# A change to a kernel

A Trainium2 kernel in Tile. Each change is traced through the code before it is run; then its result is given, and at the end why.

## The inputs

From the reference program:

~~~python
D_MODEL = 1024
BATCH = 1
SEQ = 1024
DEPTH = 1
CHUNK = 64
BAND_CHUNKS = 9
ATTN_HEADS = 8
HEAD_DIM = 64
ATTN_WIDTH = ATTN_HEADS * HEAD_DIM
POOL_WINDOWS = (2, 4, 8, 16)
POOL_GROUPS = len(POOL_WINDOWS)
POOL_WIDTH = D_MODEL // 2
POOL_GROUP_DIM = POOL_WIDTH // POOL_GROUPS
MAX_REL_DIST = 256
N_REL = 2 * MAX_REL_DIST + 1
D_FF = 2816
CONV_WIDTH = 3
N_BRANCH = 2
IN_WIDTH = 3 * ATTN_WIDTH + POOL_WIDTH + N_BRANCH * D_MODEL
EPS = 1e-6
kernel_name = "hybrid_chunk_attn_pool_sandwich"
_drawn_inputs = setup_inputs
def setup_inputs(seed: int = 0) -> dict:
    key = jax.random.key(seed)
    ks = jax.random.split(key, 20)
    f32 = jnp.float32
    def nrm(k, shape, s):
        return jax.random.normal(k, shape, f32) * s
    return {
        "x": jax.random.normal(ks[0], (BATCH, SEQ, D_MODEL), f32),
        "norm_mix_pre": 1.0 + nrm(ks[1], (DEPTH, D_MODEL), 0.05),
        "w_in": nrm(ks[2], (DEPTH, D_MODEL, IN_WIDTH), D_MODEL ** -0.5),
        "b_gate": nrm(ks[3], (DEPTH, N_BRANCH * D_MODEL), 0.01),
        "rel_bias": nrm(ks[4], (DEPTH, ATTN_HEADS, N_REL), 0.1),
        "w_attn_out": nrm(ks[5], (DEPTH, ATTN_WIDTH, D_MODEL), ATTN_WIDTH ** -0.5),
        "w_pool_group": nrm(ks[6], (DEPTH, POOL_GROUPS, POOL_GROUP_DIM, POOL_GROUP_DIM), POOL_GROUP_DIM ** -0.5),
        "pool_scale": 1.0 + nrm(ks[7], (DEPTH, POOL_WIDTH), 0.1),
        "w_pool_out": nrm(ks[8], (DEPTH, POOL_WIDTH, D_MODEL), POOL_WIDTH ** -0.5),
        "w_o": nrm(ks[9], (DEPTH, D_MODEL, D_MODEL), D_MODEL ** -0.5),
        "norm_mix_post": 1.0 + nrm(ks[10], (DEPTH, D_MODEL), 0.05),
        "norm_ffn_pre": 1.0 + nrm(ks[11], (DEPTH, D_MODEL), 0.05),
        "w_up": nrm(ks[12], (DEPTH, D_MODEL, 2 * D_FF), D_MODEL ** -0.5),
        "conv_w": nrm(ks[13], (DEPTH, CONV_WIDTH, 2 * D_FF), CONV_WIDTH ** -0.5),
        "conv_b": nrm(ks[14], (DEPTH, 2 * D_FF), 0.01),
        "w_down": nrm(ks[15], (DEPTH, D_FF, D_MODEL), D_FF ** -0.5),
        "norm_ffn_post": 1.0 + nrm(ks[16], (DEPTH, D_MODEL), 0.05),
    }
def setup_inputs(seed=0):
    import zlib
    import numpy as np
    out = dict(_drawn_inputs(seed))
    spreads = {}
    factors = {'b_gate': 8.0, 'rel_bias': 6.42, 'conv_b': 7.049}
    for name, (base, spread) in spreads.items():
        noise = np.random.default_rng([zlib.crc32(name.encode()), seed]).standard_normal(out[name].shape)
        drawn = base * np.exp(spread * noise) if base else spread * noise
        out[name] = __import__('jax').numpy.asarray(drawn.astype(out[name].dtype))
    for name, factor in factors.items():
        out[name] = (out[name] * factor).astype(out[name].dtype)
    return out
~~~

## The kernel

This version passes the check below. Parts that the changes do not touch are left out, as marked.

~~~python
from contextlib import ExitStack, nullcontext
import numpy as np
import concourse.bass as bass
import concourse.tile as tile
from concourse import mybir
from concourse._compat import with_exitstack
from concourse.masks import make_identity
F32 = mybir.dt.float32
F32R = mybir.dt.float32r
AF = mybir.ActivationFunctionType
ALU = mybir.AluOpType
PSUM = bass.MemoryType.PSUM
DRAM = bass.MemoryType.DRAM
P = 128
S = 1024
D = 1024
H = 8
DH = 64
DFF = 2816
NG = DFF // P
POOL_WINDOWS = (2, 4, 8, 16)
EPS = 1e-6
C_BGATE = 0
C_PSCALE = 16
C_CB = 20
C_CW = 64
C_INV = 196
NCOL = 212
IN_PAIRS = (
# ... lines 30 to 36 left out
def trunk(ctx, tc, xn, xt, w_first, w_in, cols, gain_pre, bias, w_ao, w_pg, w_po, w_o, gains, w_up, w_dn, out):
    nc = tc.nc
    A, V, G = nc.scalar, nc.vector, nc.gpsimd
    def pool(st, name, bufs, **kw):
        if kw.get("space") is not DRAM:
            kw["reuse_waits"] = "tile"
        return st.enter_context(tc.tile_pool(name=name, bufs=bufs, **kw))
    const = pool(ctx, "const", 1)
    rawp = pool(ctx, "rawp", 6)
    wsp = pool(ctx, "wsp", 4)
    dram = ctx.enter_context(tc.tile_pool(name="dram", bufs=1, space=DRAM))
    q_d = dram.tile([4, 2, P, S], F32, name="q_d")
    k_d = dram.tile([4, 2, P, S], F32, name="k_d")
    v_d = dram.tile([4, 2, P, 1024], F32, name="v_d")
    u_d = dram.tile([4, P, S], F32, name="u_d")
    sig_d = dram.tile([16, P, S], F32, name="sig_d")
    tb_d = dram.tile([8, P, S], F32, name="tb_d")
    x1_d = dram.tile([8, P, D], F32, name="x1_d")
    g_d = dram.tile([NG, P, S], F32, name="g_d")
    c1_d = dram.tile([16, P, 512], F32, name="c1_d")
    e_d = dram.tile([2, 3, P, 512], F32, name="e_d")
    cv = const.tile([P, NCOL], F32, name="cv")
    ident = const.tile([P, P], F32, name="ident")
    def raw_tile(name):
        return rawp.tile([P, 2048], F32, tag="raw", name=name)
    def split(hi, lo, src, eng=None):
        r = A.copy(hi, src)
        (eng or V).tensor_tensor(lo, src, hi.bitcast(F32), ALU.subtract)
        return r
    def mm3(ps, wh, wl, xh, xl, start, stop):
        n = len(wh)
        for i in range(n):
            for p, (a, b) in enumerate(((wh, xh), (wh, xl), (wl, xh))):
                nc.tensor.matmul(
                    ps, a[i], b[i],
                    start=start and i == 0 and p == 0,
                    stop=stop and i == n - 1 and p == 2,
                    skip_group_check=True,
                )
    casts = []
    def split_w(src, name, eng=None, place=None):
        if place is not None:
            wt = place()
            wh, wl = wt[:, 0], wt[:, 1]
        else:
            wh = wsp.tile([P, 4, P], F32R, tag="wh", name=f"wh_{name}")
            wl = wsp.tile([P, 4, P], F32R, tag="wl", name=f"wl_{name}")
        casts.append(split(wh, wl, src, eng))
        return wh, wl
    def half_product(raw, X, psp, name, t, tag, evict, ns=1, ws=None, place=None, eng=None):
        w = raw.rearrange("p (f q k c) -> p f q k c", f=2, q=2, k=4)
        acc = [psp.tile([P, 512], F32, tag=tag, name=f"{name}_{f}{t}") for f in range(2)]
        ws = {} if ws is None else ws
        for n in range(ns):
            c = slice(n * 512 // ns, (n + 1) * 512 // ns)
            for i in range(2):
                for f in range(2):
# ... lines 94 to 96 left out
                    th, tl = X[i, t]
                    mm3(acc[f][:, c], [wh[:, k] for k in range(4)], [wl[:, k] for k in range(4)],
                        [th[:, k, c] for k in range(4)], [tl[:, k, c] for k in range(4)], i == 0, i == 1)
        for f in range(2):
            evict(f, t, acc[f], None)
    def operands(tp, q, X=None):
        X = X or {}
        T = {f"B{i + 1}{j + 1}": x for (i, j), x in X.items()}
        def sp(name, src, tag=None, cols=False):
            tag = tag or name
            hi = tp.tile([P, 4, 512], F32R, tag=f"{tag}h", name=f"{name}h")
            lo = tp.tile([P, 4, 512], F32R, tag=f"{tag}l", name=f"{name}l")
            for c in range(2):
                s = (slice(None), slice(None), slice(256 * c, 256 * c + 256)) if cols else (
                    slice(None), slice(2 * c, 2 * c + 2))
                split(hi[s], lo[s], src[s], G if name in () else None)
            T[name] = (hi, lo)
            return hi, lo
        def sub(o, a, b, eng):
            for c in range(2):
                s = slice(2 * c, 2 * c + 2)
                eng.tensor_tensor(o[:, s], a[:, s], b[:, s], ALU.subtract)
        b11, b12, b21, b22 = q[0, 0], q[0, 1], q[1, 0], q[1, 1]
        def quadrant(i, j):
            X[i, j] = sp(f"B{i + 1}{j + 1}", q[i, j], "T4" if (i, j) == (0, 1) else None, True)
        def rest():
            sub(b11, b12, b11, V)
            sp("T1", b11)
            sub(b12, b22, b12, V)
            sub(b11, b22, b11, V)
            sp("T2", b11)
            sp("T3", b12)
            sub(b21, b21, b11, V)
            sp("T4", b21)
            return T
        return X, quadrant, rest
    class Pair:
        def __init__(self, raw, T, psp, tmp, name, evict, np_=6, eng=G):
            self.early, self.seed, self.eng, self.split, self.tags = False, False, eng, {}, "mm"
            self.weights(raw)
            self.T, self.psp, self.tmp, self.name, self.evict, self.np_ = T, psp, tmp, name, evict, np_
        def weights(self, raw):
            if raw is None:
                return
            w = raw.rearrange("p (f q k c) -> p f q k c", f=2, q=2, k=4)
            self.w11, self.w12, self.w21, self.w22 = w[:, 0, 0], w[:, 0, 1], w[:, 1, 0], w[:, 1, 1]
        def st(self, n):
            return self.tmp.tile([P, 4, P], F32, tag="S", name=f"{n}_{self.name}", bufs=4)
        def pt(self, n):
            return self.tmp.tile([P, 512], F32, tag="pp", name=f"{n}_{self.name}", bufs=self.np_)
        def bank(self, n):
            return self.psp.tile([P, 512], F32, tag=n, name=f"{n}_{self.name}")
        def prep(self, n, wsrc):
            self.split[n] = split_w(wsrc, f"{n}_{self.name}")
        def prod(self, ps, wsrc, tn, start, n):
            if n not in self.split:
                self.prep(n, wsrc)
            wh, wl = self.split.pop(n)
            th, tl = self.T[tn]
            mm3(ps, [wh[:, i] for i in range(4)], [wl[:, i] for i in range(4)],
                [th[:, i] for i in range(4)], [tl[:, i] for i in range(4)], start, True)
        def first(self):
            self.s1 = self.st("s1")
            self.eng.tensor_tensor(self.s1, self.w21, self.w22, ALU.add)
        def sums(self):
            self.s2, self.s4, self.s3 = self.st("s2"), self.st("s4"), self.st("s3")
            self.eng.tensor_tensor(self.s2, self.s1, self.w11, ALU.subtract)
            self.eng.tensor_tensor(self.s4, self.w12, self.s2, ALU.subtract)
            self.eng.tensor_tensor(self.s3, self.w11, self.w21, ALU.subtract)
        def p5(self):
            self.Y = self.bank("Y")
            self.c5 = self.pt("p5")
            self.prod(self.Y, self.s1, "T1", True, "5")
            if self.early and not self.seed:
                V.tensor_tensor(self.c5, self.Y, self.c1, ALU.add)
            else:
                A.copy(self.c5, self.Y)
        def begin(self, w, c1):
            self.early, self.c1 = True, c1
            if w is None:
                return
            w = w.rearrange("p (q k c) -> p q k c", q=2, k=4)
            self.w11, self.w12 = w[:, 0], w[:, 1]
        def p1(self):
            if self.early:
                self.X = self.bank(self.tags[0])
            else:
                self.X = self.bank("X")
                self.c1 = self.pt("p1")
            self.prod(self.X, self.w11, "B11", True, "1")
            A.copy(self.c1, self.X)
        def p2(self):
            Z = self.bank(self.tags[1] if self.early else "Z")
            self.prod(Z, self.w12, "B21", True, "2")
            self.evict(0, 0, Z, self.c1)
        def p6(self):
            self.u2 = self.pt("u2")
            if self.early:
                self.X = self.bank("X")
            if self.seed:
                A.copy(self.X, self.c1)
            self.prod(self.X, self.s2, "T2", self.early and not self.seed, "6")
            if self.early and not self.seed:
                V.tensor_tensor(self.u2, self.X, self.c1, ALU.add)
            else:
                A.copy(self.u2, self.X)
        def p3(self):
            self.prod(self.Y, self.s4, "B22", False, "3")
            self.evict(0, 1, self.Y, self.u2)
        def p7(self, last):
            self.prod(self.X, self.s3, "T3", False, "7")
            if last:
                self.c7 = self.pt("p7")
                A.copy(self.c7, self.X)
            self.evict(1, 1, self.X, self.c5)
        def p4(self, last):
            X, c = (self.bank("Z"), self.c7) if last else (self.X, self.c1 if self.early and not self.seed else None)
            self.prod(X, self.w22, "T4", last, "4")
            self.evict(1, 0, X, c)
    def run_pair(pair, after, hooks=(), begun=False):
        hooks = dict(hooks)
        def hook(n):
            if n in hooks:
                hooks[n]()
# ... lines 221 to 236 left out
    eps = const.tile([P, 1], F32, name="eps")
    G.memset(eps, EPS)
    def rstd_of(r, ssq, tmp, n, off=eps):
        v = tmp.tile([P, n], F32, tag="rs_v", name="rs_v")
        s = tmp.tile([P, n], F32, tag="rs_s", name="rs_s")
        a = tmp.tile([P, n], F32, tag="rs_a", name="rs_a")
# ... lines 243 to 246 left out
            V.scalar_tensor_tensor(a, r, r, v, ALU.mult, ALU.mult)
        else:
            V.tensor_tensor(a, r, r, ALU.mult)
            V.tensor_tensor(a, a, v, ALU.mult)
        V.tensor_scalar(a, a, -0.5, 1.5, ALU.mult, ALU.add)
        V.tensor_tensor(r, r, a, ALU.mult)
        return root
    def transpose_to(q, src, t, ps_tile, ev="AA"):
        js = slice((t % 4) * P, (t % 4) * P + P)
        for i in range(2):
            ps = ps_tile()
            for b in range(4):
                c = (4 * i + b) * P
                nc.tensor.transpose(ps[:, b * P:(b + 1) * P], src[:, c:c + P], ident)
            (A.copy if ev[i] == "A" else V.tensor_copy)(
                q[i, t // 4][:, :, js], ps.rearrange("p (k n) -> p k n", k=4))
    class Halves:
        def __init__(self, *parts):
            self.parts = parts
        def __getitem__(self, at):
            return self.parts[at[1] // 2][:, at[1] % 2]
    mx = [[], []]
    heads, last = {}, {}
    hdp = ExitStack()
    hd = pool(hdp, "heads", 1)
    def load_head(h):
        m, e = h // 2, h % 2
        qk = hd.tile([P, 2, S], F32R, tag=f"qk{e}", name=f"qk{h}")
        kl = hd.tile([P, S], F32R, tag=f"kl{e}", name=f"kl{h}")
        bt = hd.tile([P, 640], F32, tag=f"bt{e}", name=f"bt{h}")
        qs, kh = qk[:, 0], qk[:, 1]
        nc.sync.dma_start(qs.bitcast(F32), q_d[m].rearrange("i (r e) n -> (i r) e n", e=2)[:, e])
        ks = k_d[m].rearrange("i (r e) n -> (i r) e n", e=2)[:, e]
        nc.sync.dma_start(kh.bitcast(F32), ks)
        nc.sync.dma_start(kl[0:64].bitcast(F32), ks[64:128])
        nc.sync.dma_start(kl[64:128].bitcast(F32), ks[0:64])
        last["load"] = nc.sync.dma_start(bt, bias[h])
        heads[h] = qs, kh, kl, bt
    with ExitStack() as ph:
        Tp = pool(ph, "Tp1", 1)
        tmp = pool(ph, "tmp1", 2)
        psp = pool(ph, "ps1", 2, space=PSUM)
        raws = {}
        def load_win(pi):
            raws[pi] = raw_tile(f"win{pi}")
            nc.sync.dma_start(raws[pi], w_in[pi])
        def half_tile(name):
            return tmp.tile([P, 512], F32, tag="pp", bufs=6, name=name)
        def out_tile(f, dt=F32):
            return tmp.tile([P, 512], dt, tag="hl", name=f)
        def two(tag, name):
            return [Tp.tile([P, 4, 512], F32R, tag=tag + x, name=name + x) for x in "hl"]
        XR = [(hd.tile([P, 4, 512], F32R, tag=f"qk{i}", name=f"XRh{i}"),
               Halves(*[hd.tile([P, 2, 512], F32R, tag=f"{x}{i}", name=f"XRl{i}{x}") for x in ("kl", "bt")]))
              for i in range(2)]
        xts = []
        for n, tag in enumerate(("T1h", "T1l", "T2h", "T2l")):
            x2 = Tp.tile([P, 2, D], F32, tag=tag, name=f"x{n}")
            xts += [x2[:, 0], x2[:, 1]]
        sq = Tp.tile([P, D], F32, tag="B22h", name="sq")
        Tp.tile([P, D], F32, tag="B22l", name="b22l")
        wr = [raw_tile(f"wfirst{i}").rearrange("p (k n) -> p k n", k=4) for i in range(2)]
        q = {(i, j): raw_tile(f"xq{i}{j}").rearrange("p (k n) -> p k n", k=4)
             for j in range(2) for i in range(2)}
        for tag in "mYXZ":
            psp.tile([P, 512], F32, tag=tag, name=f"bank{tag}")
        gn = const.tile([P, 8], F32, name="gn")
        A.dma_start(gn, gain_pre)
        NP = len(IN_PAIRS)
        w12 = {}
        def load_w12(n):
            w12[n] = tmp.tile([P, 1024], F32, tag="o", bufs=4, name=f"w12_{n}")
            nc.sync.dma_start(w12[n], w_in[n][:, :1024])
        for c in (slice(0, 1), slice(1, 2), slice(2, 4)):
            nc.sync.dma_start(q[0, 0][:, c], xt[0, 0][:, c])
            nc.sync.dma_start(wr[0][:, c], w_first[0][:, c])
        for c in (slice(0, 2), slice(2, 4)):
            nc.sync.dma_start(q[1, 0][:, c], xt[1, 0][:, c])
            nc.sync.dma_start(wr[1][:, c], w_first[1][:, c])
        load_w12(4)
        for n in range(4):
            nc.sync.dma_start(xts[n], xn[n])
        nc.sync.dma_start(cv, cols)
        load_w12(5)
        nc.sync.dma_start(q[0, 1], xt[0, 1])
        load_w12(6)
        for n in range(4, 8):
            nc.sync.dma_start(xts[n], xn[n])
        load_w12(7)
        nc.sync.dma_start(q[1, 1], xt[1, 1])
        warm = const.tile([P, 1], F32, name="warm")
        G.memset(warm, 1.0)
        A.activation(warm, warm, AF.Sqrt)
        make_identity(nc, ident)
        def gain(i, k):
            return gn[:, 4 * i + k:4 * i + k + 1]
        def split_raw(i, k):
            hi, lo = XR[i]
            A.activation(hi[:, k], q[i, 0][:, k], AF.Identity, scale=gain(i, k))
            V.scalar_tensor_tensor(lo[:, k], q[i, 0][:, k], gain(i, k), hi[:, k].bitcast(F32),
                                   ALU.mult, ALU.subtract)
        def products(acc, i, k):
            place = None if i else lambda: Tp.tile([P, 2, 4, P], F32R, tag=("T3h", "T3l", "T4h", "T4l")[k], name="w0s")
            wh, wl = split_w(wr[i][:, k].rearrange("p (b c) -> p b c", b=4), f"first{i}{k}", None, place)
            th, tl = XR[i]
            for p, (w, x) in enumerate(((wh, th), (wh, tl), (wl, th))):
                for b in range(4):
                    nc.tensor.matmul(acc[b], w[:, b], x[:, k], start=k == p == 0,
                                     stop=k == 3 and p == 2, skip_group_check=True)
        ssq = tmp.tile([P, 8], F32, tag="ssq", name="ssq", bufs=1)
        rst = tmp.tile([P, 8], F32, tag="rst", name="rst", bufs=1)
        Rb = {}
        def scales(j):
            s = slice(4 * j, 4 * j + 4)
            for t in range(4 * j, 4 * j + 4):
                A.activation(sq, xts[t], AF.Square, accum_out=ssq[:, t:t + 1])
            return rstd_of(rst[:, s], ssq[:, s], tmp, 4)
        def spread(j):
            bc = tmp.tile([P, 4, P], F32, tag="S", name=f"bc{j}", bufs=4)
            V.tensor_copy(bc, rst[:, 4 * j:4 * j + 4].unsqueeze(2).to_broadcast([P, 4, P]))
            ps = psp.tile([P, 512], F32, tag="mX"[j == 0], name=f"rps{j}")
            for t in range(4):
                nc.tensor.transpose(ps[:, t * P:(t + 1) * P], bc[:, t], ident)
            Rb[j] = out_tile(f"R{j}") if j else tmp.tile([P, 512], F32, name="R0", bufs=1)
            A.copy(Rb[j], ps)
        def normalise(i, j):
            for k in range(4):
                x = q[i, j][:, k]
                V.scalar_tensor_tensor(x, x, gain(i, k), Rb[j], ALU.mult, ALU.mult)
        T = {"B11": XR[0], "B21": XR[1]}
        def operand(name, src):
            hi, lo = T[name] = two(name, name)
            for c in range(2):
                s = slice(2 * c, 2 * c + 2)
                split(hi[:, s], lo[:, s], src[:, s])
        def sub(o, a, b):
            for c in range(2):
                s = slice(2 * c, 2 * c + 2)
                V.tensor_tensor(o[:, s], a[:, s], b[:, s], ALU.subtract)
        def store_split(dst, src, eng, scale=None):
            d = tmp.tile([P, 2, 512], F32R, tag="o", bufs=4, name="hl")
            hi, lo = d[:, 0], d[:, 1]
            if scale is None:
                split(hi, lo, src)
            else:
                A.activation(hi, src, AF.Copy, scale=scale)
                V.scalar_tensor_tensor(lo, src, scale, hi.bitcast(F32), ALU.mult, ALU.subtract)
            eng.dma_start(dst.rearrange("a p n -> p a n"), d.bitcast(F32))
        vds = []
        def put(fb, f, t, d, src):
# ... lines 397 to 411 left out
        def evict_in(fb):
            def evict(f, t, ps, add):
                d = half_tile(f"d{fb[f]}_{t}")
                if add is not None:
                    V.tensor_tensor(d, ps, add, ALU.add)
                elif fb[f] < 16:
                    A.copy(d, ps)
                if (f, t, fb) == (1, 1, IN_PAIRS[-4]):
                    A.activation(warm, d[:, :1], AF.Exp, scale=0.0)
                put(fb, f, t, d, ps if add is None else d)
            return evict
        def values():
            for b, t, d in vds:
                pv = psp.tile([P, 512], F32, tag="m", name="vps")
                for i in range(4):
                    nc.tensor.transpose(pv[:, i * P:(i + 1) * P], d[:, i * P:(i + 1) * P], ident)
                pv = pv.rearrange("p (k h d) -> p k h d", k=4, h=2)
                vt = tmp.tile([P, 4, 2, 2, DH], F32R, tag="o", bufs=4, name="vt")
                split(vt[:, :, :, 0, :], vt[:, :, :, 1, :], pv)
                nc.sync.dma_start(v_d[b - 8, t], vt.bitcast(F32).rearrange("p k h a d -> p (k h a d)"))
            vds.clear()
        def pooled_load(m):
            u = tmp.tile([P, S], F32, tag="o", name=f"u{m}", bufs=4)
            nc.sync.dma_start(u, u_d[m])
            return u
        def pooled_path(m, u):
            w = POOL_WINDOWS[m]
            src = u
            step = 1
            while step < w:
                dst = tmp.tile([P, S], F32, tag="o", bufs=4, name=f"pl{m}_{step}")
                V.tensor_copy(dst[:, :step], src[:, :step])
                V.tensor_tensor(dst[:, step:], src[:, step:], src[:, :S - step], ALU.add)
                src = dst
                step *= 2
            e = w - 1
            V.tensor_tensor(src[:, :e], src[:, :e], cv[:, C_INV:C_INV + e], ALU.mult)
            V.tensor_tensor(src[:, :e], src[:, :e], u[:, :e], ALU.subtract)
            V.scalar_tensor_tensor(src[:, e:], src[:, e:], 1.0 / w, u[:, e:], ALU.mult, ALU.subtract)
            hi = tmp.tile([P, S], F32R, tag="o", bufs=4, name=f"pdh{m}")
            lo = tmp.tile([P, S], F32R, tag="o", bufs=4, name=f"pdl{m}")
            split(hi, lo, src)
            return m, hi, lo
        def pooled_out(m, hi, lo):
            wg = tmp.tile([P, P], F32, tag="S", bufs=4, name=f"wg{m}")
            nc.sync.dma_start(wg, w_pg[m])
            wgh = out_tile(f"wgh{m}", F32R)[:, :P]
            wgl = out_tile(f"wgl{m}", F32R)[:, :P]
            split(wgh, wgl, wg)
            for j in range(2):
                s = slice(512 * j, 512 * j + 512)
                ps = psp.tile([P, 512], F32, tag="m", name=f"mxp{m}")
                mm3(ps, [wgh], [wgl], [hi[:, s]], [lo[:, s]], True, True)
                mo = half_tile(f"mo{m}")
                A.activation(mo, ps, AF.Identity, scale=cv[:, C_PSCALE + m:C_PSCALE + m + 1])
                split(*(mx[x][m // 2][:, m % 2, s] for x in range(2)), mo)
        first_yb = []
        def split_yb(m):
            wr = tmp.tile([P, 4, P], F32, tag="S", name=f"wr_yb{m}", bufs=4)
            (G if m else nc.sync).dma_start(wr, w_po[m])
            first_yb.append(split_w(wr, f"yb{m}", V))
        pairs = []
        def begin(n):
            p = Pair(None, T, psp, tmp, f"i{n}", None, 6, V if n < 3 else G)
            p.begin(w12.get(n), half_tile(f"c1_{n}"))
            p.seed = True
            p.tags = ("XY", "YZ", "XZ", "Ym")[n - 4 if n < 6 else 2 + n % 2]
            def evict(f, t, ps, add):
                d = half_tile(f"d{IN_PAIRS[n][0]}_0")
                V.tensor_tensor(d, ps, add, ALU.add)
                V.tensor_tensor(d, d, Rb[0], ALU.mult)
                put(IN_PAIRS[n], 0, 0, d, d)
            p.evict = evict
            pairs.append(p)
            return p
        def keep_p1(n):
            A.dma_start(c1_d[n], pairs[n].c1)
        def turn(n):
            p = pairs[n]
            p.weights(raws[n])
            p.c1 = tmp.tile([P, 512], F32, tag="c1", name=f"c1b_{n}", bufs=1)
            nc.sync.dma_start(p.c1, c1_d[n])
            V.tensor_tensor(p.c1, p.c1, Rb[0], ALU.mult)
            p.evict = evict_in(IN_PAIRS[n])
            return p
        acc = [[psp.tile([P, 512], F32, tag=tag, name=f"first{i}{b}") for b, tag in enumerate(t)]
               for i, t in enumerate(("XXYY", "ZZmm"))]
        with tc.manual_schedule(engines={nc.scalar.engine}):
            for i in range(2):
                for k in range(4):
                    split_raw(i, k)
                    products(acc[i], i, k)
            for n in range(4):
                A.copy(begin(n).c1, acc[0][n])
            begin(4)
            pairs[4].prep("1", pairs[4].w11)
            pairs[4].prep("2", pairs[4].w12)
            for n in range(4):
                keep_p1(n)
            scales(0)
        pairs[4].p1()
        keep_p1(4)
        spread(0)
        pairs[4].p2()
        for n in range(4):
            pairs[n].evict(0, 0, acc[1][n], pairs[n].c1)
        load_win(0)
        load_win(1)
        extra = {
            5: (lambda: normalise(0, 0), lambda: scales(1)),
            6: (lambda: spread(1), lambda: normalise(0, 1)),
            7: (lambda: sub(q[0, 0], q[0, 1], q[0, 0]),),
            8: (lambda: operand("T1", q[0, 0]), lambda: normalise(1, 1)),
            9: (lambda: sub(q[0, 0], q[1, 1], q[0, 0]),),
            10: (lambda: operand("T2", q[0, 0]),),
            11: (lambda: operand("B22", q[1, 1]),),
            12: (lambda: normalise(1, 0), lambda: sub(q[0, 1], q[1, 1], q[0, 1])),
            13: (lambda: operand("T3", q[0, 1]),),
            14: (lambda: sub(q[1, 0], q[1, 0], q[0, 0]),),
        }
        for n in range(5, NP):
            if n + 3 < NP:
                load_w12(n + 3)
            p = begin(n)
            with tc.high_priority():
                p.prep("1", p.w11)
            p.p1()
            keep_p1(n)
            with tc.high_priority():
                p.prep("2", p.w12)
            p.p2()
            values()
            for x in extra.get(n, ()):
                x()
        values()
        pair, nxt, third = turn(0), turn(1), pairs[2]
        pair.first()
        pair.sums()
        with tc.high_priority():
            pair.prep("5", pair.s1)
            pair.prep("6", pair.s2)
        pair.p5()
        nxt.first()
        with tc.high_priority():
            nxt.prep("5", nxt.s1)
        pair.prep("3", pair.s4)
        nxt.p5()
        pair.prep("7", pair.s3)
        pair.p6()
        nxt.sums()
        pair.p3()
        operand("T4", q[1, 0])
        nxt.p6()
        nxt.prep("3", nxt.s4)
        nxt.p3()
        pair.p7(False)
        load_win(2)
        load_win(3)
        turn(2)
        third.first()
        nxt.p7(False)
        third.sums()
        pair.p4(False)
        third.p5()
        nxt.p4(False)
        pair, pd = third, None
        for pi in range(2, NP):
            fb = IN_PAIRS[pi]
            for n in (pi + 1, pi + 2):
                if n < NP and n not in raws and (pi < 9 or n == pi + 1):
                    load_win(n)
            if pi in (7, 11):
                for x in range(2):
                    mx[x].append(rawp.tile([P, 2, S], F32R, tag="raw", name=f"mx{x}{pi}"))
            m = {6: 0, 8: 1, 10: 2, 12: 3}.get(pi)
            u = None if m is None else pooled_load(m)
            after = turn(pi + 1) if pi + 1 < NP else None
            run_pair(pair, after,
                     {"p6": lambda: split_yb(0), "p7": lambda: split_yb(1)} if after is None else (), True)
            pair = after
            values()
            if pd is not None:
                pooled_out(*pd)
            pd = None if u is None else pooled_path(m, u)
        load_head(0)
        load_head(1)
    atp = ExitStack()
    ap_ = pool(atp, "atp", 1, side="right")
    ath = ap_.tile([P, 4, S], F32R, name="ath")
    atl = ap_.tile([P, 4, S], F32R, name="atl")
    wrp = pool(atp, "wrp", 2, side="right")
    def load_block(wsrc, m, name):
        wr = wrp.tile([P, 4, P], F32, tag="wr", name=f"wr_{name}{m}")
        nc.sync.dma_start(wr, wsrc[m])
        return wr
    def out_block(wr, m, xh, xl, ps_tile, name, eng=None):
        wh, wl = split_w(wr, f"{name}{m}", eng)
        r = []
        for j in range(2):
            s = slice(512 * j, 512 * j + 512)
            ps = ps_tile(s)
            mm3(ps, [wh[:, i] for i in range(4)], [wl[:, i] for i in range(4)],
                [xh[:, i, s] for i in range(4)], [xl[:, i, s] for i in range(4)], True, True)
            r.append((s, ps))
        return r
    yas = {}
    def load_ya(m):
        st = wrp.tile([P, 2, S], F32, tag="ya", name=f"ya{m}", bufs=3)
        nc.sync.dma_start(st[:, 0], sig_d[m])
        nc.sync.dma_start(st[:, 1], tb_d[m])
        yas[m] = st[:, 0], st[:, 1], load_block(w_ao, m, "ya")
    with ExitStack() as ph:
# ... lines 624 to 628 left out
        psf.tile([P, 512], F32, tag="f", name="bankf")
        def load_pair(m):
            vv = rawp.tile([P, 8, 2, 2, DH], F32R, tag="raw", name=f"vv{m}")
            nc.sync.dma_start(vv.bitcast(F32).rearrange("p (t k) h a d -> p t (k h a d)", t=2),
                              v_d[m].rearrange("t p n -> p t n"))
            vvs[m] = vv
        def load_wy(m):
            wys[m] = atn.tile([P, 4, P], F32, tag="wy", name=f"wr_yb{m}")
            nc.sync.dma_start(wys[m], w_po[m])
        def load_yb(m):
            if 2 < m < 8:
                load_wy(m)
            sg = atn.tile([P, S], F32, tag="sg", name=f"sgb{m}")
            nc.sync.dma_start(sg, sig_d[8 + m])
            ybs[m] = sg
        def scores(h, J):
            qs, kh, kl, bt = heads[h]
            pes = []
            for a in range(2):
# ... lines 648 to 650 left out
                pst = psS.tile([P, 1024], F32, tag="s", name="pst")
# ... lines 652 to 667 left out
                sm = atn.tile([P, 640], F32, tag="sm", name="sm", bufs=3)
                so = sm.rearrange("p (c n) -> p c n", c=2) if n == 640 else sm[:, :n]
                st = atn.tile([P, 4], F32, tag="st", name="st", bufs=6)
                V.tensor_tensor_reduce(so, sv, bv, -1.0, 3e38, ALU.add, ALU.min, st[:, 0:1])
                pe = atn.tile([P, 640], F32, tag="pe", name="pe", bufs=6)
# ... lines 673 to 678 left out
        def transposed(J, pes):
# ... lines 680 to 689 left out
            for runs in banks:
                tp = psT.tile([P, 512], F32, tag="t", name="tp")
# ... lines 692 to 706 left out
        def values_of(h, J):
            m, e = h // 2, h % 2
            vv = vvs[m]
            if J % 2 == 0:
                avs[h] = psf.tile([P, 512], F32, tag="f", name="f")
# ... lines 712 to 724 left out
            sm2 = atn.tile([P, 512], F32, tag="sm2", name="sm2")
# ... lines 726 to 729 left out
        def yb_units():
            for m in range(8):
                sg = ybs[m]
                wh, wl = first_yb[m] if m < 2 else split_w(wys[m], f"yb{m}", V)
                for j in range(2):
                    s = slice(512 * j, 512 * j + 512)
                    ps = psf.tile([P, 512], F32, tag="f" if m == 0 and j else "yb", name="ybp")
                    for i in (0, 2):
# ... lines 738 to 747 left out
                        yield
        with tc.high_priority():
            load_yb(0)
            pend = {0: scores(0, 0)}
# ... lines 752 to 754 left out
        PT = []
        for i in range(2):
            pth = atn.tile([P, 6, 256], F32R, name=f"pth{i}", bufs=1)
            ptl = atn.tile([P, 6, 256], F32R, name=f"ptl{i}", bufs=1)
# ... lines 759 to 763 left out
        NU = [2, 2, 0, 1, 0, 1, 1, 2] + [0, 1, 1, 2] * 5 + [0, 1, 1, 1, 1, 1]
        steps = [(h, J) for h in range(H) for J in range(4)]
        for i in range(len(steps) + 2):
            if 0 < i < len(steps):
                h, J = steps[i]
                if J == 0 and 0 < h < 7:
                    load_head(h + 1)
                    if h % 2:
                        with tc.issue_after(last["load"].ins):
                            load_pair(h // 2 + 1)
                pend[i] = scores(h, J)
            if i == 1:
                with tc.issue_after(last["pst"].ins):
                    for _ in range(NU[i]):
                        next(units)
            if 1 <= i <= len(steps):
                transposed(steps[i - 1][1], pend.pop(i - 1))
            if i == 0:
                with tc.issue_after(last["pst"].ins):
                    for _ in range(NU[i]):
                        next(units)
# ... lines 785 to 798 left out
    mix = [[[(mp if j else home).tile([P, 4, 512], F32R, tag=f"m{i + 1}{x}", name=f"mix{j}{i}{x}")
# ... lines 800 to 802 left out
    def load_wo(k2):
        raw = raw_tile(f"wo{k2}")
        nc.sync.dma_start(raw.rearrange("p (k n) -> p k n", k=2),
                          w_o[2 * k2:2 * k2 + 2].rearrange("k p n -> p k n"))
        return raw
    def split_wo(raw, wop, eng=None):
        for k in range(2):
            hi = wop.tile([P, D], F32R, tag="woh", name="woh")
            lo = wop.tile([P, D], F32R, tag="wol", name="wol")
            split(hi, lo, raw[:, k * D:(k + 1) * D], eng)
            wo.append((hi, lo))
    with ExitStack() as ph:
        psy = pool(ph, "psy", 2, space=PSUM)
        wraw = []
        for m in range(8):
# ... lines 818 to 822 left out
            y = psy.tile([P, S], F32, tag="y", name="y")
            out_block(wr, m, ath, atl, lambda s: y[:, s], "ya", G if m else V)
            for s in (slice(0, S),) if m < 7 else (slice(0, 512), slice(512, S)):
                V.tensor_tensor(sg[:, s], y[:, s], sg[:, s], ALU.mult)
# ... lines 827 to 838 left out
    def load_wup(g):
        raws[g] = raw_tile(f"wup{g}")
        nc.sync.dma_start(raws[g], w_up[g])
# ... lines 842 to 845 left out
    with ExitStack() as ph:
# ... lines 847 to 849 left out
        gp = tmp.tile([P, D], F32, name="gp", bufs=1)
        gf = tmp.tile([P, D], F32, name="gf", bufs=1)
# ... lines 852 to 854 left out
        def load_x(t):
            xts[t] = tmp.tile([P, D], F32, tag="xt", name=f"xt{t}", bufs=3)
            nc.sync.dma_start(xts[t], xn[t])
        pss = []
        def norms(t, xt, ps):
            st = tmp.tile([P, 4], F32, tag="st4", name=f"st{t}")
            x1 = tmp.tile([P, D], F32, tag="x1", name=f"x1_{t}", bufs=1)
            tg = tmp.tile([P, D], F32, tag="tg", name=f"tg{t}", bufs=1)
            A.activation(x1, ps, AF.Square, accum_out=st[:, 0:1])
            V.tensor_tensor(tg, ps, gp, ALU.mult)
            rstd_of(st[:, 1:2], st[:, 0:1], tmp, 1)
            V.scalar_tensor_tensor(x1, tg, st[:, 1:2], xt, ALU.mult, ALU.add)
            (nc.sync if t < 7 else G).dma_start(x1_d[t], x1)
            A.activation(xt, x1, AF.Square, accum_out=st[:, 2:3])
            V.tensor_tensor(tg, x1, gf, ALU.mult)
            rstd_of(st[:, 3:4], st[:, 2:3], tmp, 1)
            V.tensor_scalar(xt, tg, st[:, 3:4], None, ALU.mult)
        def turn(t):
            transpose_to(q, xts[t], t, lambda: pst4.tile([P, 512], F32, tag="tp4", name="tp4"))
        X = {}
        def first(i):
            hi = home.tile([P, 4, 512], F32R, tag=f"m{i + 1}h", name=f"B{i + 1}1h")
            lo = home.tile([P, 4, 512], F32R, tag=f"m{i + 1}l", name=f"B{i + 1}1l")
            for c in range(4):
                split(hi[:, c], lo[:, c], q[i, 0][:, c])
            X[i, 0] = (hi, lo)
# ... lines 881 to 884 left out
        for t in range(8):
            if 0 < t < 7:
                load_x(t + 1)
            xt = xts[t]
            ps = psw.tile([P, D], F32, tag="wo", name=f"wops{t}")
            mh, ml = mix[t // 4]
# ... lines 891 to 903 left out
            pss.append(ps)
        with tc.high_priority():
            norms(7, xts[7], pss[7])
        turn(6)
        ups = [Pair(raws[g], Tu, psu, None, f"u{g}", None, 4, V) for g in range(2)]
        Tu["B11"], Tu["B21"] = X[0, 0], X[1, 0]
        for n, w, b in (("1", ups[0].w11, "B11"), ("2", ups[0].w12, "B21")):
            acc0.append(ups[0].bank("m"))
            ups[0].prod(acc0[-1], w, b, True, n)
        turn(7)
    mixp.close()
    KH = NG // 2
    CH = (range(0, 4), range(4, 8), range(8, KH))
# ... lines 917 to 931 left out
    def split_a(src, n):
        hi, lo = split_w(src.rearrange("p (k c) -> p k c", k=4), n)
        return hi.rearrange("p k c -> p (k c)"), lo.rearrange("p k c -> p (k c)")
    with ExitStack() as ph:
        tmp = pool(ph, "tmp5", 2)
        Tp = pool(ph, "Tp5", 1)
        psp = pool(ph, "ps5", 2, space=PSUM)
        hus, hcs, added = {}, {}, {}
        def new_hu(g):
            hus[g] = [tmp.tile([P, S], F32, tag="hu", name=f"hu{g}_{f}", bufs=4) for f in range(2)]
        def evict_up(g):
            def evict(f, t, ps, add):
                if g not in hus:
                    new_hu(g)
                d = hus[g][f][:, 512 * t:512 + 512 * t]
                with tc.high_priority() if (f, t) == (1, 1) else nullcontext():
                    if add is None:
                        A.copy(d, ps)
                    else:
                        added[f, t] = V.tensor_tensor(d, ps, add, ALU.add)
            return evict
        def pair_up(g):
            return Pair(raws[g], Tu, psp, tmp, f"u{g}", evict_up(g), 4, V if g == 5 else G)
        def operand(name, src):
            hi, lo = Tu[name] = [Tp.tile([P, 4, 512], F32R, tag=name + x, name=name + x) for x in "hl"]
            for c in range(2):
                s = slice(2 * c, 2 * c + 2)
                split(hi[:, s], lo[:, s], src[:, s])
        def sub(o, a, b):
            for c in range(2):
                s = slice(2 * c, 2 * c + 2)
                V.tensor_tensor(o[:, s], a[:, s], b[:, s], ALU.subtract)
        def ahead(g):
            p = Pair(None, Tu, psu, tmp, f"u{g}", None, 4)
            w = Tp.tile([P, 1024], F32, tag=("T3h", "T3l", "T4h")[g - 2], name=f"w12_{g}")
            nc.sync.dma_start(w, w_up[g][:, :1024])
            p.begin(w, p.pt("p1"))
            def evict(f, t, ps, add):
                d = p.pt("p2")
                V.tensor_tensor(d, ps, add, ALU.add)
                nc.sync.dma_start(e_d[0, g - 2], d)
            def first():
                p.p1()
                nc.sync.dma_start(e_d[1, g - 2], p.c1)
            def prep(n):
                with tc.high_priority():
                    p.prep(n, p.w11 if n == "1" else p.w12)
            p.evict, p.first_product, p.early_prep, p.seed = evict, first, prep, True
            return p
        def turn_of(p, g):
            new_hu(g)
            nc.sync.dma_start(hus[g][0][:, :512], e_d[0, g - 2])
            p.evict = evict_up(g)
        def conv(g, f):
            b = g + NG * f
            hu = hus[g][f]
            c = hcs[g, f] = tmp.tile([P, S], F32, tag="hc", name=f"hc{g}_{f}", bufs=3)
            A.activation(c, hu, AF.Identity, scale=cv[:, C_CW + 88 + b:C_CW + 89 + b],
                         bias=cv[:, C_CB + b:C_CB + b + 1])
            for i in range(2):
                n = 2 - i
                w = C_CW + 44 * i + b
                V.scalar_tensor_tensor(c[:, n:], hu[:, :S - n], cv[:, w:w + 1], c[:, n:],
                                       ALU.mult, ALU.add)
        def gate(g):
            val, gt = hcs[g, 0], hcs[g, 1]
            A.activation(gt, gt, AF.Gelu_apprx_tanh)
            V.tensor_tensor(val, val, gt, ALU.mult)
            (G if g >= NG - 2 else nc.sync).dma_start(g_d[g], val)
        seq = [0, 1, 5, 2, 6, 3, 7, 4] + list(range(8, NG))
        for at, g in enumerate(seq):
# ... lines 1003 to 1010 left out
            if g == 0:
                new_hu(0)
                new_hu(1)
                for i, p in enumerate(ups):
                    p.early, p.tmp, p.c1, p.evict = True, tmp, hus[i][1][:, :512], evict_up(i)
                p0, p1 = ups
                A.copy(p0.c1, acc0[0])
                p0.evict(0, 0, acc0[1], p0.c1)
                es = {g: ahead(g) for g in (2, 3, 4)}
                e2, e3, e4 = es[2], es[3], es[4]
                p1.prep("1", p1.w11)
                p1.prep("2", p1.w12)
                p1.p1()
                e2.early_prep("1")
                ready = casts[-1].ins
                p1.p2()
                e2.early_prep("2")
                sub(q[0, 0], q[0, 1], q[0, 0])
                e2.first_product()
                e3.early_prep("1")
                with tc.issue_after(ready):
                    operand("T1", q[0, 0])
                e2.p2()
                e3.early_prep("2")
                p0.first()
                sub(q[0, 0], q[1, 1], q[0, 0])
                e3.first_product()
                e4.early_prep("1")
# ... lines 1039 to 1053 left out
                p1.prep("5", p1.s1)
                sub(q[0, 1], q[1, 1], q[0, 1])
                p0.p3()
                p0.prep("7", p0.s3)
# ... lines 1058 to 1061 left out
                p1.p6()
                sub(q[1, 0], q[1, 0], q[0, 0])
                p1.prep("3", p1.s4)
                p1.p3()
# ... lines 1066 to 1070 left out
                for i, p in enumerate((e2, e3, e4)):
                    p.c1 = c1s[:, i]
                pair = pair_up(5)
                pair.first()
# ... lines 1075 to 1081 left out
            elif g != 1:
# ... lines 1083 to 1093 left out
                def early(at=at, prev=prev):
                    if at == 2:
                        gate(0)
                        conv(prev, 0)
                    conv(prev, 1)
                def late(at=at, g=g, pair=pair):
                    with tc.issue_after(added[1, 1].ins) if at < 5 else nullcontext():
                        conv(g, 0)
                run_pair(pair, after, {"p1": early, "p6": lambda prev=prev: gate(prev), "p7": late}, begun)
                pair = after
            if g == NG - 1:
                with tc.high_priority():
                    pre = [(split_a(blk["a11"][k], f"p1a{k}"), split_a(blk["b11"][k], f"p1b{k}")) for k in range(2)]
                conv(g, 1)
                gate(g)
    upp.close()
    with ExitStack() as ph:
# ... lines 1111 to 1113 left out
        def place(shape, dt, tag, name=None):
            return dn.tile(shape, dt, tag=tag, name=name or tag)
# ... lines 1116 to 1119 left out
        for n in ("b11_2", "b21_0", "a12_0", "a12_1", "b21_1", "b21_2", "a21_0", "b22_0", "b12_0", "a12_2",
                  "a21_1", "b22_1", "b12_1", "a21_2", "b22_2", "b12_2", "a22_0", "a22_1", "a22_2"):
            load_chunk(n[:3], int(n[-1]), places.get(n))
        a11, a12, a21, a22 = (blk[n] for n in ("a11", "a12", "a21", "a22"))
        b11, b12, b21, b22 = (blk[n] for n in ("b11", "b12", "b21", "b22"))
        p1 = dn.tile([P, 4, 512], F32, name="p1")
        p7 = dn.tile([P, 4, 512], F32, name="p7")
        X = [psd.tile([P, 512], F32, name=f"X{t}") for t in range(4)]
        Y = [psd.tile([P, 512], F32, name=f"Y{t}") for t in range(4)]
        def split_b(src, n):
            hi = ring.tile([P, 512], F32R, tag="bh", name=f"bh_{n}")
            lo = ring.tile([P, 512], F32R, tag="bl", name=f"bl_{n}")
            split(hi, lo, src)
            return hi, lo
        def prod_t(ps, t, oa, ob, start, stop):
            tk = slice(t * P, t * P + P)
            mm3(ps[t], [o[0][:, tk] for o in oa], [o[1][:, tk] for o in oa],
                [o[0] for o in ob], [o[1] for o in ob], start, stop)
        def prod(ps, a, b, n, start, sums=(), ks=range(KH)):
            for k in ks:
                for eng, o, x, y, op in sums:
                    eng.tensor_tensor(o[k], x[k], y[k], op)
                with tc.high_priority() if k < 2 and n != "p1" else nullcontext():
                    oa, ob = split_a(a[k], f"{n}a{k}"), split_b(b[k], f"{n}b{k}")
                for t in range(4):
                    prod_t(ps, t, [oa], [ob], start and k == 0, k == KH - 1)
        SUB, ADD = ALU.subtract, ALU.add
        with tc.high_priority():
            for k in range(2):
                for t in range(4):
# ... lines 1150 to 1193 left out
        def stat(tt, c, src):
            if tt not in st:
                st[tt] = ring.tile([P, 4], F32, tag="st6", name=f"st6_{tt}", bufs=8)
            A.activation(sq, src, AF.Square, accum_out=st[tt][:, c:c + 1])
            if c == 0:
                V.tensor_scalar(st[tt][:, 2:3], st[tt][:, 0:1], 1.0 / D, EPS, ALU.mult, ALU.add)
        def finish(tt, o):
            s = st[tt]
            rstd_of(s[:, 3:4], s[:, 1:2], ring, 1, s[:, 2:3])
            for c in range(2):
                V.scalar_tensor_tensor(o[c], o[c], s[:, 3:4], x1s[tt][:, h[c]], ALU.mult, ALU.add)
                nc.sync.dma_start(out[tt][:, h[c]], o[c])
# ... lines 1206 to 1222 left out
def _layout(inp):
# ... lines 1224 to 1226 left out
    r["xn"] = x.reshape(8, P, D)
    r["xt"] = x.reshape(2, 512, 2, 4, P).transpose(2, 0, 4, 3, 1)
    def pairs(w, pr):
        nb = w.shape[1] // P
        w = w.reshape(2, 4, P, nb, P)
        w = w[:, :, :, np.array(pr)]
        return w.transpose(3, 2, 4, 0, 1, 5).reshape(len(pr), P, 2048)
# ... lines 1234 to 1236 left out
    r["w_first"] = w_in.reshape(2, 4, P, -1, P)[:, :, :, np.array(IN_PAIRS[:4])[:, 0]].transpose(
        0, 2, 1, 3, 4).reshape(2, P, 4, 512)
    r["w_in"] = pairs(w_in, IN_PAIRS)
    inv = np.broadcast_to((1.0 / np.arange(1, 17)).astype(np.float32)[:, None], (16, P))
    cw = a["conv_w"][0].reshape(3 * 44, P)
# ... lines 1242 to 1248 left out
    def blocks(w):
        return w.reshape(4, P, 8, P).transpose(2, 1, 0, 3)
# ... lines 1251 to 1254 left out
    r["gains"] = np.concatenate([a["norm_mix_pre"], a["norm_mix_post"], a["norm_ffn_pre"], a["norm_ffn_post"]], 0)
    r["w_up"] = pairs(a["w_up"][0], [(i, NG + i) for i in range(NG)])
    r["w_dn"] = a["w_down"][0].reshape(NG, P, D)
    return {k: np.ascontiguousarray(v) for k, v in r.items()}
def kernel(**inputs):
# ... lines 1260 to 1263 left out
    for name, a in _layout(inputs).items():
        arrays[f"in_{name}"] = a
        args.append(nc.dram_tensor(f"in_{name}", a.shape, mybir.dt.from_np(a.dtype),
                                   kind="ExternalInput").ap())
    args.append(nc.dram_tensor("out_0_dram", (8, P, D), F32, kind="ExternalOutput").ap())
    with tile.TileContext(nc) as tc:
        trunk(tc, *args)
    r = run_bass_kernel_spmd(nc, [arrays], core_ids=[0])
    return r.results[0]["out_0_dram"].reshape(1, S, D)
~~~

## The check

Each version is built for the chip and then run in the instruction-level simulator with its race detector on. The run must end, and the outputs must be finite and agree with the reference within bounds. A version can fail by a data race, a semaphore race, a deadlock, NaN or inf, wrong values, a read of memory that it has not written, or a refusal by the build. The simulator fills memory that was never written with NaN and refuses most reads of bytes that still belong to an earlier tile. Tile gives a tile its slot at its first write; tiles of one tag take their slots in the order in which the code first writes them, while other ready work may be reordered; a deadlock over slots is found when the kernel is built.

## Change 1, to the kernel above

~~~diff
--- before.py
+++ after.py
@@ -304,7 +304,7 @@
             x2 = Tp.tile([P, 2, D], F32, tag=tag, name=f"x{n}")
             xts += [x2[:, 0], x2[:, 1]]
         sq = Tp.tile([P, D], F32, tag="B22h", name="sq")
-        Tp.tile([P, D], F32, tag="B22l", name="b22l")
+        c1_4 = Tp.tile([P, 4, 512], F32, tag="B22l", name="c1_4")
         wr = [raw_tile(f"wfirst{i}").rearrange("p (k n) -> p k n", k=4) for i in range(2)]
         q = {(i, j): raw_tile(f"xq{i}{j}").rearrange("p (k n) -> p k n", k=4)
              for j in range(2) for i in range(2)}
@@ -328,12 +328,11 @@
             nc.sync.dma_start(xts[n], xn[n])
         nc.sync.dma_start(cv, cols)
         load_w12(5)
-        nc.sync.dma_start(q[0, 1], xt[0, 1])
-        load_w12(6)
         for n in range(4, 8):
             nc.sync.dma_start(xts[n], xn[n])
+        load_w12(6)
         load_w12(7)
-        nc.sync.dma_start(q[1, 1], xt[1, 1])
+        nc.sync.dma_start(q[0, 1], xt[0, 1])
         warm = const.tile([P, 1], F32, name="warm")
         G.memset(warm, 1.0)
         A.activation(warm, warm, AF.Sqrt)
@@ -473,7 +472,7 @@
         pairs = []
         def begin(n):
             p = Pair(None, T, psp, tmp, f"i{n}", None, 6, V if n < 3 else G)
-            p.begin(w12.get(n), half_tile(f"c1_{n}"))
+            p.begin(w12.get(n), half_tile(f"c1_{n}") if n > 3 else c1_4[:, n])
             p.seed = True
             p.tags = ("XY", "YZ", "XZ", "Ym")[n - 4 if n < 6 else 2 + n % 2]
             def evict(f, t, ps, add):
@@ -513,25 +512,29 @@
         keep_p1(4)
         spread(0)
         pairs[4].p2()
-        for n in range(4):
-            pairs[n].evict(0, 0, acc[1][n], pairs[n].c1)
-        load_win(0)
-        load_win(1)
+        def first_results():
+            for n in range(4):
+                pairs[n].evict(0, 0, acc[1][n], pairs[n].c1)
+        def roots():
+            with tc.issue_after(scales(1).ins):
+                first_results()
         extra = {
-            5: (lambda: normalise(0, 0), lambda: scales(1)),
+            5: (roots, lambda: normalise(0, 0)),
             6: (lambda: spread(1), lambda: normalise(0, 1)),
             7: (lambda: sub(q[0, 0], q[0, 1], q[0, 0]),),
             8: (lambda: operand("T1", q[0, 0]), lambda: normalise(1, 1)),
             9: (lambda: sub(q[0, 0], q[1, 1], q[0, 0]),),
             10: (lambda: operand("T2", q[0, 0]),),
             11: (lambda: operand("B22", q[1, 1]),),
-            12: (lambda: normalise(1, 0), lambda: sub(q[0, 1], q[1, 1], q[0, 1])),
+            12: (lambda: load_win(0), lambda: load_win(1), lambda: normalise(1, 0), lambda: sub(q[0, 1], q[1, 1], q[0, 1])),
             13: (lambda: operand("T3", q[0, 1]),),
             14: (lambda: sub(q[1, 0], q[1, 0], q[0, 0]),),
         }
         for n in range(5, NP):
             if n + 3 < NP:
                 load_w12(n + 3)
+            if n == 6:
+                nc.sync.dma_start(q[1, 1], xt[1, 1])
             p = begin(n)
             with tc.high_priority():
                 p.prep("1", p.w11)
@@ -540,7 +543,8 @@
             with tc.high_priority():
                 p.prep("2", p.w12)
             p.p2()
-            values()
+            if n == 8:
+                values()
             for x in extra.get(n, ()):
                 x()
         values()
~~~

### Trace

1. The diff, hunk by hunk.
 - Hunk 1: the placeholder for tag `B22l` in `Tp` becomes a used tile `c1_4`, `[P, 4, 512]` F32, 8192 bytes a partition.
 - Hunk 2: on the sync queue, `xts[4..7]` now load before `w12_6` and `w12_7`; `q[0, 1]` loads after them, and the `q[1, 1]` load leaves this place.
 - Hunk 3: `begin(n)` takes `c1_4[:, n]` for n = 0..3, in place of a `pp` tile.
 - Hunk 4: the four evictions of `acc[1]` move from before the loop into `extra[5]`, inside `tc.issue_after(scales(1).ins)`. `load_win(0)` and `load_win(1)` move to `extra[12]`. The `q[1, 1]` load moves to n == 6.
 - Hunk 5: inside the loop `values()` runs only at n == 8.

2. Is `c1_4` safe? The tag `B22l` has one slot. `operand("B22", q[1, 1])` writes two F32R tiles `[P, 4, 512]`, also 8192 bytes each, so the tag does not need a larger slot for `c1_4`. The writers are `A.copy(begin(n).c1, acc[0][n])` for n = 0..3. The readers are `keep_p1(n)`, a DMA to `c1_d[n]`, and the eviction's `V.tensor_tensor(d, ps, add, ALU.add)`. The next owner of the slot is written at n = 11, and it waits for the release, which depends on every reader. The slice `c1_4[:, n]` is `[P, 512]`, as the old tile was. ScalarE reads PSUM and writes SBUF, which is legal. This closes.

3. Are the moved loads in place before their readers? `q[0, 1]` is first read by `normalise(0, 1)` at n = 6; its DMA is traced before the loop. `q[1, 1]` is first read by `normalise(1, 1)` at n = 8; its DMA is traced at n = 6. The gate `load_w12(n + 3)` still finds `w12[6]` and `w12[7]` filled before `begin(6)` and `begin(7)`. Every read has a tracked writer.

4. Raw slots: tag `raw` has 6. Its tiles are wfirst0, wfirst1, xq00, xq10, xq01, xq11, then win0 and win1. The write of xq11 (n = 6) still comes before win0 (n = 12), so the tag order is unchanged. At n = 12 both wfirst tiles have long been read by the first products. `turn(0)` reads `raws[0]` after the loop, when it exists. `n not in raws` in the later loop sees 0 to 3 as before.

5. PSUM, in numbers. `psp` has bufs = 2 and tags m, Y, X, Z, which makes 8 banks. The line `for i, t in enumerate(("XXYY", "ZZmm"))` gives acc[0] = X, X, Y, Y and acc[1] = Z, Z, m, m. All eight banks are taken.
 - The four `A.copy(begin(n).c1, acc[0][n])` free X, X, Y, Y.
 - Pair 4: `("XY", "YZ", "XZ", "Ym")[n - 4 if n < 6 else 2 + n % 2]` has index 0, "XY". Its p1 takes an X, `spread(0)` takes an X (`"mX"[True]`), and its p2 takes a Y. All are available.
 - Pair 5: index 1, "YZ". Its p1 takes a Y. Its p2 runs `Z = self.bank(self.tags[1] ...)`, a third tile of tag Z.

6. Who frees a Z slot for pair 5? Both slots belong to acc[1][0] and acc[1][1]. Their only readers are `pairs[0].evict` and `pairs[1].evict`. Before the change these were traced ahead of the loop. After it they are in `roots`, called by `for x in extra.get(n, ())` after `p.p2()` of the same n = 5. So the p2 product of pair 5 depends on the release of acc[1][0], whose reader is traced later.

7. Could the reader simply be scheduled early? Other ready work may be reordered, and the VectorE eviction needs only acc[1][0], `c1_4[:, 0]` and its output `d`. That output is `half_tile(f"d{IN_PAIRS[n][0]}_0")`, tag `pp` of `tmp`. Tiles of one tag take their first writes in code order. The `pp` order is now: c1 of pair 4, d of pair 4, c1 of pair 5, d of pair 5, then the d tiles of pairs 0, 1, 2, 3. The `d` of pair 5 is written by the eviction inside its p2, from the new Z tile.

8. The chain follows:
 - the p2 matmul of pair 5 needs a Z slot, hence the evictions of acc[1][0] or acc[1][1];
 - each of those first-writes a `pp` tile, which comes after pair 5's `d` in tag order;
 - pair 5's `d` is read out of the result of pair 5's p2.
 This closes on itself. Free `pp` slots do not help, since the order within the tag is what blocks. It does not depend on timing.

9. Did the earlier version have this loop? There the `pp` order was c1 of pairs 0..3, c1 of pair 4, d of pair 4, d of pairs 0..3, c1 of pair 5, d of pair 5. The evictions of acc[1] needed only `Rb[0]` for their second operation and slots freed by pair 4's `d` and by c1 tiles. Both Z slots were free before pair 5's p2. No loop there.

10. Does `issue_after` add more? `scales(1)` returns `root` from `rstd_of`, whose deciding lines are partly left out. The block adds edges only for instructions on that instruction's engine, and `scales(1)` reads `xts` and `sq`, not Z. It is harmless to the finding either way.

11. Held `values()` inputs: `put` and `IN_PAIRS` are left out, so which pairs append to `vds` is not visible. At t = 0 at most four value blocks (8..11) can exist. Four held `d` tiles plus one c1 and one d fill 6 slots, so this alone would not clearly block. Later `values()` calls take tag m, which pairs 7 and on also share; nothing there precedes the loop of step 8.

12. Weighing: the `c1_4` reuse, the DMA order and the raw slots hold. The delayed evictions leave both Z banks occupied while pair 5 asks for one, and the `pp` order forbids the only instructions that would free them. The forecast is a deadlock over slots, found when the kernel is built. What remains uncertain is only how strictly the order within `pp` is applied.

Verdict before the run: it deadlocks (chance of passing: 16 in 100).

### Result

The version deadlocked.

~~~text
DeadlockException: Deadlock detected!
Tile Z_i5_402 (needed by I-403, InstMatmult from kernel.py::70) is waiting for a slot of tag 'Z' of pool 'ps1' (bufs=2); all of that tag's slots are held by first10_157, first11_158.
Tile rps1_502 (needed by I-503, InstMatmult from kernel.py::368) is waiting for a slot of tag 'm' of pool 'ps1' (bufs=2); all of that tag's slots are held by first12_159, first13_160.
Tile wh_1_i9_632 (needed by I-634, InstTensorCopy from kernel.py::63) is waiting for a slot of tag 'wh' of pool 'wsp' (bufs=4); all of that tag's slots are held by wh_2_i5_398, wh_2_i6_480, wh_2_i7_535, wh_2_i8_579.
Tile s3_i0_981 (needed by I-984, InstTensorTensor from kernel.py::165) is waiting for a slot of tag 'S' of pool 'tmp1' (bufs=4); all of that tag's slots are held by bc1_500, s1_i0_977, s2_i0_979, s4_i0_980.
Tile c1b_1_974 (needed by I-975, InstDMACopy from kernel.py::492) is waiting for a slot of tag 'c1' of pool 'tmp1' (bufs=1); all of that tag's slots are held by c1b_0_971.
Tile win2_1137 (needed by I-1138, InstDMACopy from kernel.py::292) is waiting for a slot of tag 'raw' of pool 'rawp' (bufs=6); all of that tag's slots are held by win0_821, win1_823, xq00_106, xq01_108, xq10_107, xq11_109.
Tile bt0_2993 (needed by I-2998, InstDMACopy from kernel.py::283) is waiting for a slot of tag 'bt0' (without tag= or offset=, a tile's tag is its name) of pool 'heads' (bufs=1); all of that tag's slots are held by XRl0bt_94.
Tile bt1_3001 (needed by I-3006, InstDMACopy from kernel.py::283) is waiting for a slot of tag 'bt1' (without tag= or offset=, a tile's tag is its name) of pool 'heads' (bufs=1); all of that tag's slots are held by XRl1bt_97.
If the tiles on a line above must be live at the same time, raise bufs= for their tag or give some of them another tag.
  line 1273, in kernel: with tile.TileContext(nc) as tc:
~~~

## Trying a fix

Steps 6 to 8 found this fault. `Z_i5_402`, needed by matmul I-403, is pair 5's p2 bank; `first10_157` and `first11_158` are `acc[1][0]` and `acc[1][1]`. `first12_159` and `first13_160` hold tag `m` against `rps1_502` likewise. The repair must trace all four evictions before pair 5's p2.

~~~diff
--- before.py
+++ after.py
@@ -519,6 +519,7 @@
             with tc.issue_after(scales(1).ins):
                 first_results()
+        roots()
         extra = {
-            5: (roots, lambda: normalise(0, 0)),
+            5: (lambda: normalise(0, 0),),
             6: (lambda: spread(1), lambda: normalise(0, 1)),
             7: (lambda: sub(q[0, 0], q[0, 1], q[0, 0]),),
~~~

The `pp` order becomes c1 and d of pair 4, d of pairs 0 to 3, then c1 and d of pair 5: six tiles before pair 5, of which pair 4's c1 is released without it. The evictions free Z and m first. `scales(1)` needs only loaded `xts`, so `issue_after` adds no cycle. The remaining risk is `values()` held until n == 8; at most four held value tiles leave two `pp` slots, which likely suffices. Chance of passing: 80 in 100.

The patched version passed the check.

The run confirms that tracing `roots()` ahead of the loop cures the fault for the check; the patched version was not run on a chip.

"must trace all four" is false: one freed Z slot lets pair 5's p2 go on, and another bank tag for that p2 could serve too. In "needs only loaded `xts`", `scales(1)` also writes `sq` and statistics tiles.

The two-slot count rests on the left-out `put`. The evictions' delay past pair 5's products is given up; `issue_after` stays.

## Why change 1 failed

The deciding rule is the check's own: tiles of one tag are first written in code order. Ready work may be reordered, but an eviction's `half_tile` d cannot overtake the d of pair 5 in `pp`, and that d is read out of a Z bank that only the eviction of pair 0 or 1 would free. Before change 1 the same "YZ" request was protected because the four evictions were traced ahead of the loop.

On a chip. The build stops while the instructions are being ordered, so no program exists and nothing reaches a chip.

The trace in hindsight. The trace's forecast was right. Steps 5 to 8 decided it and hold. The message names the holders of both Z slots; that the build stopped fits the strict tag order which step 12 left open, though no `pp` line states it. The patched version's pass agrees with step 9: in both orders the d tiles of pairs 0 to 3 come ahead of the d of pair 5.

Step 11 is false in "tag m, which pairs 7 and on also share": index `2 + n % 2` gives "Ym" to odd n only, and even n from 6 takes "XZ". It also leaves out `spread(1)`, which takes `m` and appears in the message.

Step 10 is false in "reads `xts` and `sq`": `A.activation(sq, xts[t], AF.Square, ...)` writes `sq`. Its point that `scales(1)` does not read Z stands. Both steps rested in part on left-out lines of `rstd_of` and `put`, and said so. Step 7 assumed that the unseen `put` adds no `pp` tile.

To carry over. When readers of a tile are moved behind an instruction that takes a slot of the same tag, check that the slot need not come from those readers while their own first writes must follow, in the code order of some tag, a write that depends on that instruction.
